# A change to a kernel

A Trainium2 kernel in Tile. Each change is traced through the code before it is run; then its result is given, and at the end why.

## The inputs

From the reference program:

~~~python
D_MODEL = 1024
BATCH = 1
SEQ = 1024
DEPTH = 1
CHUNK = 64
MIX_WIDTH = D_MODEL
CONV_WIDTH = MIX_WIDTH // 2
RET_WIDTH = MIX_WIDTH - CONV_WIDTH
RET_HEADS = 4
RET_HEAD_DIM = RET_WIDTH // RET_HEADS
CONV_KERNEL = 31
D_FF = 4 * D_MODEL
ROPE_BASE = 10000.0
EPS = 1e-6
IN_WIDTH = 2 * CONV_WIDTH + 4 * RET_WIDTH
kernel_name = "hybrid_conv_retention_encoder"
_first_inputs = setup_inputs
_narrow_inputs = setup_inputs
_drawn_inputs = setup_inputs
def setup_inputs(seed: int = 0) -> dict:
    key = jax.random.key(seed)
    ks = jax.random.split(key, 16)
    f32 = jnp.float32
    nrm = lambda k, shape, scale: jax.random.normal(k, shape, f32) * scale
    return {
        "x": nrm(ks[0], (BATCH, SEQ, D_MODEL), 1.0),
        "norm1_g": 1.0 + nrm(ks[1], (DEPTH, D_MODEL), 0.02),
        "w_in": nrm(ks[2], (DEPTH, D_MODEL, IN_WIDTH), D_MODEL ** -0.5),
        "conv_w": nrm(ks[3], (DEPTH, CONV_KERNEL, CONV_WIDTH), CONV_KERNEL ** -0.5),
        "conv_b": nrm(ks[4], (DEPTH, CONV_WIDTH), 0.02),
        "conv_ln_g": 1.0 + nrm(ks[5], (DEPTH, CONV_WIDTH), 0.02),
        "conv_ln_b": nrm(ks[6], (DEPTH, CONV_WIDTH), 0.02),
        "ret_norm_g": 1.0 + nrm(ks[7], (DEPTH, RET_WIDTH), 0.02),
        "w_out": nrm(ks[8], (DEPTH, MIX_WIDTH, D_MODEL), MIX_WIDTH ** -0.5),
        "norm2_g": 1.0 + nrm(ks[9], (DEPTH, D_MODEL), 0.02),
        "w_ff1": nrm(ks[10], (DEPTH, D_MODEL, D_FF), D_MODEL ** -0.5),
        "w_ff2": nrm(ks[11], (DEPTH, D_FF, D_MODEL), D_FF ** -0.5),
        "final_g": 1.0 + nrm(ks[12], (D_MODEL,), 0.02),
    }
def setup_inputs(seed=0):
    import zlib
    import numpy as np
    out = dict(_first_inputs(seed))
    spreads = {}
    factors = {'norm1_g': 2.859,
     'conv_b': 15.958,
     'conv_ln_g': 46.488,
     'conv_ln_b': 52.475,
     'ret_norm_g': 20.415,
     'norm2_g': 10.484,
     'final_g': 8.263}
    for name, (base, spread) in spreads.items():
        noise = np.random.default_rng([zlib.crc32(name.encode()), seed]).standard_normal(out[name].shape)
        drawn = base * np.exp(spread * noise) if base else spread * noise
        out[name] = __import__('jax').numpy.asarray(drawn.astype(out[name].dtype))
    for name, factor in factors.items():
        out[name] = (out[name] * factor).astype(out[name].dtype)
    return out
def setup_inputs(seed=0):
    out = dict(_narrow_inputs(seed))
    wider = {'conv_ln_g': 4.18, 'conv_ln_b': 3.82, 'ret_norm_g': 3.73, 'final_g': 3.23}
    for name, times in wider.items():
        mean = out[name].mean()
        out[name] = (mean + times * (out[name] - mean)).astype(out[name].dtype)
    return out
def setup_inputs(seed=0):
    import zlib
    import numpy as np
    out = dict(_drawn_inputs(seed))
    spreads = {}
    factors = {}
    for name, (base, spread) in spreads.items():
        noise = np.random.default_rng([zlib.crc32(name.encode()), seed]).standard_normal(out[name].shape)
        drawn = base * np.exp(spread * noise) if base else spread * noise
        out[name] = __import__('jax').numpy.asarray(drawn.astype(out[name].dtype))
    for name, factor in factors.items():
        out[name] = (out[name] * factor).astype(out[name].dtype)
    return out
~~~

## The kernel

This version passes the check below.

~~~python
from contextlib import ExitStack, contextmanager
import concourse.bass as bass
import concourse.tile as tile
from concourse import mybir
from concourse.masks import make_identity
from concourse._compat import with_exitstack
F32 = mybir.dt.float32
F32R = mybir.dt.float32r
BF16 = mybir.dt.bfloat16
AF = mybir.ActivationFunctionType
ALU = mybir.AluOpType
PSUM = bass.MemoryType.PSUM
P = 128
D = 1024
S = 1024
CW = 512
H = 4
KT = 31
PAD = KT - 1
CHUNK = 64
FF = 4096
EPS = 1e-6
ND = D // P
NB = S // P
NC = CW // P
NF = FF // P
HALF = 512
GB = 2
NG = NB // GB
WARM = 11
QUOTA = (4, 16, 11, 11, 13, 33, 22, 14)
@with_exitstack
def hybrid_layer_kernel(
    ctx: ExitStack,
    tc: tile.TileContext,
    x: bass.AP,
    x_cols: bass.AP,
    w_in: bass.AP,
    w_out: bass.AP,
    w1: bass.AP,
    w2: bass.AP,
    vecs: bass.AP,
    final_g: bass.AP,
    trig: bass.AP,
    decay: bass.AP,
    out: bass.AP,
):
    nc = tc.nc
    pool = lambda name, bufs, **kw: ctx.enter_context(tc.tile_pool(name=name, bufs=bufs, **kw))
    const = pool("const", 1)
    blkp = pool("blkp", NB)
    wp = pool("wp", 13)
    rawp = pool("rawp", 2)
    cp = pool("cp", 7)
    sp = pool("sp", 11)
    tiny = pool("tiny", 8)
    ps = pool("ps", 4, space=PSUM)
    pr = pool("pr", 4, space=PSUM)
    @contextmanager
    def background():
        kept = tc.cur_priority
        tc.cur_priority = kept + 1_000_000
        yield
        tc.cur_priority = kept
    ones = const.tile([P, P], F32, name="ones")
    nc.vector.memset(ones, 1.0)
    ident = const.tile([P, P], F32, name="ident")
    make_identity(nc, ident)
    mhalf = const.tile([P, H], F32, name="mhalf")
    nc.gpsimd.memset(mhalf, -0.5)
    eps1 = const.tile([P, 1], F32, name="eps1")
    nc.gpsimd.memset(eps1, EPS)
    minus1 = const.tile([P, 1], F32, name="minus1")
    nc.gpsimd.memset(minus1, -1.0)
    NV = vecs.shape[1]
    vec = const.tile([P, NV], F32, name="vec")
    o = 0
    cols = {}
    for nm, n in (("n1", ND), ("n2", ND), ("lg", NC), ("lb", NC), ("rg", NC), ("cb", NC), ("cw", NC * KT)):
        cols[nm] = o
        o += n
    col = lambda nm, i: vec[:, cols[nm] + i : cols[nm] + i + 1]
    trg = const.tile([P, 2, NB, 64], F32, name="trg")
    dec = const.tile([P, H * P + 2 * NB * H], F32, name="dec")
    mask = dec[:, 0 : H * P].rearrange("p (h t) -> p h t", h=H)
    vdec = dec[:, H * P : H * P + NB * H].rearrange("p (b h) -> p b h", b=NB)
    oeps = dec[:, H * P + NB * H :].rearrange("p (b h) -> p b h", b=NB)
    ordered = {mybir.EngineType.PE, mybir.EngineType.Activation, mybir.EngineType.DVE}
    def load_raw(src, spare=False):
        if spare:
            raw = cp.tile(list(src.shape), F32, tag="c", name="raw")
        else:
            raw = rawp.tile(list(src.shape), F32, tag="raw", name="raw")
        nc.sync.dma_start(raw, src)
        return raw
    def split_row(raw, w, i):
        nc.scalar.activation(w[:, 0, i], raw[:, i], AF.Copy)
        nc.vector.tensor_tensor(w[:, 1, i], raw[:, i], w[:, 0, i].bitcast(F32), ALU.subtract)
    def split(raw, scales):
        w = wp.tile([P, 2] + list(raw.shape[1:]), F32R, tag="w", name="w")
        for i in range(raw.shape[1]) if scales else [slice(None)]:
            if scales is None:
                split_row(raw, w, i)
            else:
                nc.scalar.activation(w[:, 0, i], raw[:, i], AF.Copy, scale=scales[i])
                nc.vector.scalar_tensor_tensor(
                    w[:, 1, i], raw[:, i], scales[i], w[:, 0, i].bitcast(F32), ALU.mult, ALU.subtract
                )
        return w
    def load_split(src, scales):
        return split(load_raw(src), scales)
    pe_log, tap_log = [], []
    def mm3(acc, lh, ll, rh, rl, first, last):
        nc.tensor.matmul(acc, lhsT=lh, rhs=rh, start=first, stop=False)
        nc.tensor.matmul(acc, lhsT=lh, rhs=rl, start=False, stop=False)
        pe_log.append(nc.tensor.matmul(acc, lhsT=ll, rhs=rh, start=False, stop=last))
    def rstd_of(var, scale, n=1):
        m = tiny.tile([P, H], F32, tag="m", name="m")
        nc.gpsimd.tensor_scalar(m[:, :n], var, scale, EPS, ALU.mult, ALU.add)
        r = tiny.tile([P, H], F32, tag="r", name="r")
        nc.gpsimd.tensor_tensor(r[:, :n], m[:, :n], mhalf[:, :n], ALU.pow)
        return r
    def mean_sq(src):
        tr = sp.tile([P, D], BF16, tag="s", name="trash")
        ss = tiny.tile([P, 1], F32, tag="ss1", name="ss")
        nc.scalar.activation(tr, src, AF.Square, scale=D**-0.5, accum_out=ss)
        return ss
    class Columns:
        def __init__(self):
            self.tiles = {}
        def new(self, h):
            for g in range(2):
                for k in range(2):
                    self.tiles[h, g, k] = wp.tile([P, 4, HALF], F32R, tag="w", name="cols")
        def quad(self, g, k, t):
            return self.tiles[t // 4, g, k][:, :, (t % 4) * P : (t % 4 + 1) * P]
        def block(self, d, k, t):
            return self.quad(d // 4, k, t)[:, d % 4]
        def half(self, d, k, h):
            return self.tiles[h, d // 4, k][:, d % 4]
    def columns_of(src, dst, t):
        if t % 4 == 0:
            dst.new(t // 4)
        for g in range(2):
            pt = pr.tile([P, 4, P], F32, tag="r", name="pt")
            for i in range(4):
                d = 4 * g + i
                nc.tensor.transpose(out=pt[:, i], in_=src[:, d * P : (d + 1) * P], identity=ident)
            split_evac(pt, dst.quad(g, 0, t), dst.quad(g, 1, t))
    def split_evac(src, hi, lo):
        nc.scalar.activation(hi, src, AF.Copy)
        nc.vector.tensor_tensor(lo, src, hi.bitcast(F32), ALU.subtract)
    blk = [blkp.tile([P, 2, CW], F32, tag="blk", name=f"blk{b}") for b in range(NB)]
    flat = lambda b: blk[b].rearrange("p n e -> p (n e)")
    hT = Columns()
    def chunk_w(c):
        return [load_split(w_in[c, i], None) for i in range(ND // 2)]
    def proj_tokens(w, b, acc, d, first, last):
        lh = hT.block(d, 0, b)
        ll = hT.block(d, 1, b)
        mm3(acc, lh, ll, w[d // 2][:, 0, d % 2], w[d // 2][:, 1, d % 2], first, last)
    def bank(i):
        if i % 2:
            return pr.tile([P, HALF], F32, tag="r", name="acc")
        return ps.tile([P, HALF], F32, tag="mm", name="acc")
    def proj_group(w, blocks, i=0):
        accs = [bank(i) for _ in blocks]
        for d in range(ND):
            for a, b in zip(accs, blocks):
                proj_tokens(w, b, a, d, d == 0, d == ND - 1)
        return accs
    r1 = {}
    def evac_v(b, acc):
        nc.vector.scalar_tensor_tensor(
            blk[b][:, 0].rearrange("p (h e) -> p h e", h=H),
            acc.rearrange("p (h e) -> p h e", h=H),
            r1[b],
            vdec[:, b].unsqueeze(2).broadcast_to([P, H, P]),
            ALU.mult,
            ALU.mult,
        )
    def split_cols(raw, dp, h):
        for i in range(2):
            split_col(raw, dp, h, i)
    def split_col(raw, dp, h, i):
        d = 2 * dp + i
        hi, lo = hT.half(d, 0, h), hT.half(d, 1, h)
        nc.scalar.activation(hi, raw[:, i], AF.Copy, scale=col("n1", d))
        nc.vector.scalar_tensor_tensor(lo, raw[:, i], col("n1", d), hi.bitcast(F32), ALU.mult, ALU.subtract)
    def stats(t):
        xt = cp.tile([P, D], F32, tag="c", name="xt")
        nc.sync.dma_start(xt, x[t * P : (t + 1) * P, :])
        r1[t] = const.tile([P, 1], F32, name=f"r1_{t}")
        m = tiny.tile([P, 1], F32, tag="nmr", name="m1")
        nc.gpsimd.tensor_tensor(m, mean_sq(xt), eps1, ALU.add)
        nc.gpsimd.tensor_tensor(r1[t], m, mhalf[:, 0:1], ALU.pow)
    def glu_accs(j):
        return [[bank(j) for _ in range(2)] for _ in range(2)]
    def glu_proj(w, j, accs, d, h):
        for q in range(2):
            lo = (2 * j + q) * P
            mm3(
                accs[q][h],
                w[d // 2][:, 0, d % 2, lo : lo + P],
                w[d // 2][:, 1, d % 2, lo : lo + P],
                hT.half(d, 0, h),
                hT.half(d, 1, h),
                d == 0,
                d == ND - 1,
            )
    glu, marks = [], []
    def glu_gate(accs):
        g = cp.tile([P, PAD + S], F32, tag="c", name="glu")
        nc.gpsimd.memset(g[:, 0:PAD], 0.0)
        for h in range(2):
            zg = sp.tile([P, HALF], F32, tag="s", name="zg")
            nc.vector.tensor_tensor(zg, accs[1][h], r1_row[h], ALU.mult)
            sg = sp.tile([P, HALF], F32, tag="s", name="sg")
            nc.scalar.activation(sg, zg, AF.Sigmoid)
            sr = sp.tile([P, HALF], F32, tag="s", name="sr")
            nc.gpsimd.tensor_tensor(sr, sg, r1_row[h], ALU.mult)
            nc.vector.tensor_tensor(g[:, PAD + h * HALF : PAD + (h + 1) * HALF], accs[0][h], sr, ALU.mult)
        glu.append(g)
        marks.append(len(pe_log))
    for h in range(2):
        hT.new(h)
    xc = [[cp.tile([P, 2, HALF], F32, tag="c", name="xcol") for _ in range(2)] for _ in range(ND // 2)]
    nc.sync.dma_start(vec, vecs)
    raws = [rawp.tile([P, 2, CW], F32, tag="raw", name="raw") for _ in range(ND // 2)]
    for i in range(2):
        nc.sync.dma_start(xc[0][0][:, i], x_cols[0, 0][:, i])
        nc.sync.dma_start(raws[0][:, i], w_in[1, 0][:, i])
    nc.sync.dma_start(xc[0][1], x_cols[0, 1])
    for i in range(1, ND // 2):
        nc.sync.dma_start(xc[i][0], x_cols[i, 0])
        nc.sync.dma_start(raws[i], w_in[1, i])
        nc.sync.dma_start(xc[i][1], x_cols[i, 1])
    w = []
    accs = glu_accs(0)
    with tc.manual_schedule(engines=ordered):
        idle = pr.tile([P, 4, P], F32, tag="r", name="idle")
        for i in range(WARM):
            nc.tensor.matmul(idle[:, i % 4], lhsT=ones, rhs=ones, start=True, stop=True)
        warm = tiny.tile([P, 1], F32, tag="ss1", name="warm")
        nc.scalar.activation(warm, mhalf[:, 0:1], AF.Square)
        for i in range(ND // 2):
            w.append(wp.tile([P, 2, 2, CW], F32R, tag="w", name="w"))
            for k in range(2):
                split_col(xc[i][0], i, 0, k)
                split_row(raws[i], w[i], k)
            split_cols(xc[i][1], i, 1)
            for h in range(2):
                for d in (2 * i, 2 * i + 1):
                    glu_proj(w, 0, accs, d, h)
    nc.sync.dma_start(dec, decay)
    for t in range(NB):
        stats(t)
    first, accs = accs, [[bank(1)], [bank(1)]]
    for d in range(ND):
        glu_proj(w, 1, accs, d, 0)
    r1_row = []
    for h in range(2):
        pb = pr.tile([P, 4, P], F32, tag="r", name="pb")
        for i in range(4):
            diag = sp.tile([P, P], F32, tag="s", name="diag")
            nc.gpsimd.tensor_scalar(diag, ident, r1[4 * h + i], None, ALU.mult)
            nc.tensor.matmul(pb[:, i], lhsT=ones, rhs=diag, start=True, stop=True)
        row = sp.tile([P, HALF], F32, tag="s", name="row")
        nc.scalar.activation(row, pb.rearrange("p i t -> p (i t)"), AF.Copy)
        r1_row.append(row)
    nc.sync.dma_start(trg, trig)
    glu_gate(first)
    wv = chunk_w(0)
    for q in range(2):
        accs[q].append(bank(1))
    for d in range(ND):
        glu_proj(w, 1, accs, d, 1)
    glu_gate(accs)
    def glu_tile(w, j):
        accs = glu_accs(j)
        for d in range(ND):
            for h in range(2):
                glu_proj(w, j, accs, d, h)
        return accs
    for g in range(NG):
        if g == NG - 1:
            w = chunk_w(2)
        pair = range(GB * g, GB * g + GB)
        for t, acc in zip(pair, proj_group(wv, pair, g)):
            evac_v(t, acc)
    marks.append(len(pe_log))
    for j in range(2):
        if j == 1:
            wk = chunk_w(3)
        glu_gate(glu_tile(w, j))
    ys = []
    with background():
        for c in range(NC):
            y = cp.tile([P, S], F32, tag="c", name="y")
            tap = lambda k: col("cw", c * KT + k)
            nc.scalar.activation(y, glu[c][:, 0:S], AF.Identity, bias=col("cb", c), scale=tap(0))
            for k in range(1, KT):
                tap_log.append(
                    nc.vector.scalar_tensor_tensor(y, glu[c][:, k : k + S], tap(k), y, ALU.mult, ALU.add)
                )
            ys.append(y)
    def rotary(b, acc, dst):
        a4 = acc.rearrange("p (h k f) -> p h k f", h=H, k=2)
        t1 = sp.tile([P, CW], F32, tag="s", name="t1")
        t2 = sp.tile([P, H, 2, 64], F32, tag="s", name="t2")
        cos = trg[:, 0, b].unsqueeze(1).broadcast_to([P, 2 * H, 64])
        sin = trg[:, 1, b].unsqueeze(1).broadcast_to([P, H, 64])
        nc.vector.scalar_tensor_tensor(
            t1.rearrange("p (k f) -> p k f", f=64), acc.rearrange("p (k f) -> p k f", f=64), r1[b], cos, ALU.mult, ALU.mult
        )
        for k in range(2):
            nc.vector.scalar_tensor_tensor(t2[:, :, k], a4[:, :, 1 - k], r1[b], sin, ALU.mult, ALU.mult)
        t14 = t1.rearrange("p (h k f) -> p h k f", h=H, k=2)
        d4 = dst.rearrange("p (h k f) -> p h k f", h=H, k=2)
        nc.vector.tensor_tensor(d4[:, :, 0], t14[:, :, 0], t2[:, :, 0], ALU.subtract)
        nc.vector.tensor_tensor(d4[:, :, 1], t14[:, :, 1], t2[:, :, 1], ALU.add)
    w = wk
    for g in range(2):
        if g == 1:
            wq = chunk_w(4)
        for b, acc in zip(range(4 * g, 4 * g + 4), proj_group(w, range(4 * g, 4 * g + 4), g)):
            rotary(b, acc, blk[b][:, 1])
    marks.append(len(pe_log))
    state = [None]
    pstate = pr.tile([P, H, P], F32, tag="r", name="pstate")
    def rotated(b, acc):
        qr = sp.tile([P, CW], F32, tag="s", name="qr")
        rotary(b, acc, qr)
        return qr
    def retention(b, qr):
        v = blk[b][:, 0].rearrange("p (h e) -> p h e", h=H)
        k = blk[b][:, 1].rearrange("p (h e) -> p h e", h=H)
        pk = pr.tile([P, H, P], F32, tag="r", name="pk")
        for h in range(H):
            nc.tensor.transpose(out=pk[:, h], in_=k[:, h], identity=ident)
        kT = sp.tile([P, H, P], F32, tag="s", name="kT")
        nc.scalar.activation(kT, pk, AF.Copy)
        pq = pr.tile([P, H, P], F32, tag="r", name="pq")
        for h in range(H):
            nc.tensor.transpose(out=pq[:, h], in_=qr[:, h * P : (h + 1) * P], identity=ident)
        qT = sp.tile([P, H, P], F32, tag="s", name="qT")
        nc.scalar.activation(qT, pq, AF.Copy)
        old = state[0]
        if b < NB - 1:
            for h in range(H):
                nc.tensor.matmul(
                    pstate[:, h], lhsT=k[:, h], rhs=v[:, h],
                    start=b == 0 and h == 0, stop=b == NB - 2, skip_group_check=True,
                )
            state[0] = sp.tile([P, H, P], F32, tag="s", name="state")
            nc.scalar.activation(state[0], pstate, AF.Copy)
        yield
        psc = pr.tile([P, H, P], F32, tag="r", name="psc")
        for h in range(H):
            nc.tensor.matmul(psc[:, h], lhsT=kT[:, h], rhs=qT[:, h], start=True, stop=True)
        sT = sp.tile([P, H, P], F32, tag="s", name="sT")
        nc.vector.tensor_tensor(sT, psc, mask, ALU.mult)
        yield
        po = pr.tile([P, H, P], F32, tag="r", name="po")
        for h in range(H):
            nc.tensor.matmul(po[:, h], lhsT=sT[:, h], rhs=v[:, h], start=True, stop=old is None)
            if old is not None:
                nc.tensor.matmul(po[:, h], lhsT=qT[:, h], rhs=old[:, h], start=False, stop=True)
        ss = tiny.tile([P, H], F32, tag="ss", name="sso")
        tr = sp.tile([P, H, P], BF16, tag="s", name="trash")
        for h in range(H):
            nc.scalar.activation(tr[:, h], po[:, h], AF.Square, scale=P**-0.5, accum_out=ss[:, h : h + 1])
        m = tiny.tile([P, H], F32, tag="m", name="mo")
        nc.gpsimd.tensor_tensor(m, ss, oeps[:, b], ALU.add)
        r = tiny.tile([P, H], F32, tag="r", name="ro")
        nc.gpsimd.tensor_tensor(r, m, mhalf, ALU.pow)
        for h in range(H):
            nc.scalar.activation(v[:, h], po[:, h], AF.Copy, scale=r[:, h : h + 1])
        yield
    def retain(waiting):
        runs = [retention(b, qr) for b, qr in waiting]
        for _ in range(3):
            for run in runs:
                next(run)
    waiting = []
    for g in range(NG):
        if g == NG - 1:
            wg = chunk_w(5)
        blocks = range(GB * g, GB * g + GB)
        accs = proj_group(wq, blocks)
        retain(waiting)
        waiting = [(b, rotated(b, acc)) for b, acc in zip(blocks, accs)]
    marks.append(len(pe_log))
    def load_wo(first, scales):
        return [
            load_split(w_out[first + c].unsqueeze(1), [col("rg", c)] if scales else None) for c in range(NC)
        ]
    def out_proj(wo, mh, ml):
        accs = []
        for n in range(2):
            acc = ps.tile([P, HALF], F32, tag="mm", name="acc")
            for c in range(NC):
                mm3(
                    acc, mh[:, c], ml[:, c],
                    wo[c][:, 0, 0, n * HALF : (n + 1) * HALF],
                    wo[c][:, 1, 0, n * HALF : (n + 1) * HALF],
                    c == 0, c == NC - 1,
                )
            accs.append(acc)
        return accs
    def split_tiles(src):
        mh = sp.tile([P, NC, P], F32R, tag="s", name="mh")
        ml = sp.tile([P, NC, P], F32R, tag="s", name="ml")
        split_evac(src, mh, ml)
        return mh, ml
    def ret_side(b):
        xr = [sp.tile([P, HALF], F32, tag="s", name="xr") for _ in range(2)]
        for n in range(2):
            nc.sync.dma_start(xr[n], x[b * P : (b + 1) * P, n * HALF : (n + 1) * HALF])
        pt = pr.tile([P, NC, P], F32, tag="r", name="pt")
        for c in range(NC):
            nc.tensor.transpose(out=pt[:, c], in_=blk[b][:, 0, c * P : (c + 1) * P], identity=ident)
        return split_tiles(pt), xr
    rsides = {}
    for g in range(NG):
        if g == NG - 1:
            wo = load_wo(NC, True)
        blocks = range(GB * g, GB * g + GB)
        accs = proj_group(wg, blocks)
        retain(waiting)
        waiting = []
        for b, acc in zip(blocks, accs):
            sg = sp.tile([P, CW], F32, tag="s", name="sg")
            nc.scalar.activation(sg, acc, AF.Silu, scale=r1[b])
            nc.vector.tensor_tensor(blk[b][:, 0], blk[b][:, 0], sg, ALU.mult)
            if b in (4, 5):
                rsides[b - 4] = ret_side(b - 4)
    normed, sides = {}, {}
    def conv_norm(b):
        py = pr.tile([P, NC, P], F32, tag="r", name="py")
        for c in range(NC):
            nc.tensor.transpose(out=py[:, c], in_=ys[c][:, b * P : (b + 1) * P], identity=ident)
        st = tiny.tile([P, 6], F32, tag="st", name="st")
        nc.vector.bn_stats(st, py.rearrange("p c e -> p (c e)"))
        mv = tiny.tile([P, 2], F32, tag="mv", name="mv")
        nc.vector.bn_aggr(mv, st)
        r = rstd_of(mv[:, 1:2], 1.0)
        yn = sp.tile([P, CW], F32, tag="s", name="yn")
        nmr = tiny.tile([P, 1], F32, tag="nmr", name="nmr")
        nc.gpsimd.tensor_scalar(nmr, mv[:, 0:1], r[:, 0:1], -1.0, ALU.mult, ALU.mult)
        nc.scalar.activation(
            yn, py.rearrange("p c e -> p (c e)"), AF.Identity, bias=nmr[:, 0:1], scale=r[:, 0:1]
        )
        normed[b] = yn
    def conv_side(b):
        yn = normed.pop(b)
        pt = pr.tile([P, NC, P], F32, tag="r", name="pt")
        for c in range(NC):
            nc.tensor.transpose(out=pt[:, c], in_=yn[:, c * P : (c + 1) * P], identity=ident)
        a = sp.tile([P, NC, P], F32, tag="s", name="a")
        for c in range(NC):
            nc.scalar.activation(a[:, c], pt[:, c], AF.Silu, bias=col("lb", c), scale=col("lg", c))
        sides[b] = split_tiles(a)
    marks.append(len(pe_log))
    for b in range(NB):
        if b + 2 < NB:
            rsides[b + 2] = ret_side(b + 2)
        if b == NB - 2:
            woa = load_wo(0, False)
        if b >= NB - 3:
            conv_norm(b - (NB - 3))
        if b >= NB - 2:
            conv_side(b - (NB - 2))
        (mh, ml), xr = rsides.pop(b)
        for n, acc in enumerate(out_proj(wo, mh, ml)):
            nc.vector.tensor_tensor(blk[b][:, n], acc, xr[n], ALU.add)
    marks.append(len(pe_log))
    i = 0
    for (a, b), n in zip(zip(marks, marks[1:]), QUOTA):
        for j in range(n):
            if i < len(tap_log):
                pe = pe_log[min(a + (b - a) * j // n, len(pe_log) - 1)]
                tc.add_manual_dep(
                    tap_log[i].ins if hasattr(tap_log[i], "ins") else tap_log[i],
                    (pe.ins if hasattr(pe, "ins") else pe).name,
                    mybir.DependencyInfo(mybir.DependencyClass.NoSync, mybir.DependencyReason.DATA),
                    reason="VectorE's time goes to the matmuls first",
                )
            i += 1
    h2T = Columns()
    r2 = {}
    for b in range(NB):
        if b + 3 < NB:
            conv_norm(b + 3)
        if b + 2 < NB:
            conv_side(b + 2)
        if b >= 1:
            columns_of(flat(b - 1), h2T, b - 1)
        for n, acc in enumerate(out_proj(woa, *sides.pop(b))):
            nc.vector.tensor_tensor(blk[b][:, n], acc, blk[b][:, n], ALU.add)
        r2[b] = const.tile([P, 1], F32, name=f"r2_{b}")
        m = tiny.tile([P, 1], F32, tag="nmr", name="m2")
        nc.gpsimd.tensor_tensor(m, mean_sq(flat(b)), eps1, ALU.add)
        nc.gpsimd.tensor_tensor(r2[b], m, minus1, ALU.pow)
    hid = {}
    def load_split1(f):
        return split(load_raw(w1[f]), [col("n2", d) for d in range(ND)])
    def ff1_half(f, w, h):
        acc = pr.tile([P, HALF], F32, tag="r", name="acc1")
        for d in range(ND):
            mm3(
                acc, w[:, 0, d], w[:, 1, d],
                h2T.half(d, 0, h),
                h2T.half(d, 1, h),
                d == 0, d == ND - 1,
            )
        rl = sp.tile([P, HALF], F32, tag="s", name="rl")
        nc.scalar.activation(rl, acc, AF.Relu)
        sq = sp.tile([P, HALF], F32, tag="s", name="sq")
        nc.vector.scalar_tensor_tensor(sq, acc, 0.0, rl, ALU.max, ALU.mult)
        hi, lo = hid[f]
        sl = slice(h * HALF, (h + 1) * HALF)
        split_evac(sq, hi[:, sl], lo[:, sl])
    def new_hid(f):
        hid[f] = (
            cp.tile([P, S], F32R, tag="c", name="hid_h"),
            cp.tile([P, S], F32R, tag="c", name="hid_l"),
        )
    def ff1(f):
        w = load_split1(f)
        new_hid(f)
        for h in range(2):
            ff1_half(f, w, h)
    fg = [sp.tile([P, HALF], F32, tag="s", name="fg") for _ in range(2)]
    for n in range(2):
        nc.sync.dma_start(fg[n], final_g[n * HALF : (n + 1) * HALF].partition_broadcast(P))
    def ff2_piece(w, fs, b, lo, hi):
        acc = ps.tile([P, hi - lo], F32, tag="mm", name="acc2")
        for i, f in enumerate(fs):
            h, l = hid[f]
            mm3(
                acc, h[:, b * P : (b + 1) * P], l[:, b * P : (b + 1) * P],
                w[i][:, 0, 0, lo:hi],
                w[i][:, 1, 0, lo:hi],
                i == 0, i == len(fs) - 1,
            )
        xb = flat(b)[:, lo:hi]
        nc.vector.scalar_tensor_tensor(xb, acc, r2[b], xb, ALU.mult, ALU.add)
        return xb
    def w2_of(fs):
        return [load_split(w2[f].unsqueeze(1), None) for f in fs]
    def ff2(fs):
        w = w2_of(fs)
        for b in range(NB):
            for n in range(2):
                ff2_piece(w, fs, b, n * HALF, (n + 1) * HALF)
    def store(b, r, gained=None, halves=(1, 0)):
        for n in halves:
            ot = sp.tile([P, HALF], F32, tag="s", name="ot")
            if gained is None:
                nc.vector.scalar_tensor_tensor(ot, blk[b][:, n], r, fg[n], ALU.mult, ALU.mult)
            elif n:
                nc.vector.tensor_scalar(ot, gained[n], r, None, ALU.mult)
            else:
                nc.scalar.activation(ot, gained[n], AF.Copy, scale=r)
            nc.sync.dma_start(out[b * P : (b + 1) * P, n * HALF : (n + 1) * HALF], ot)
    def ff2_last(fs):
        w = w2_of(fs)
        rs = []
        for b in range(NB):
            last = b == NB - 1
            cuts = [0, HALF, D - HALF // 2, D] if last else [0, HALF, D]
            var = eps1
            for i, (lo, hi) in enumerate(zip(cuts, cuts[1:])):
                xb = ff2_piece(w, fs, b, lo, hi)
                tr = sp.tile([P, HALF], BF16, tag="s", name="trash")
                ss = tiny.tile([P, 1], F32, tag="ss1", name="ss")
                nc.scalar.activation(tr[:, : hi - lo], xb, AF.Square, scale=D**-0.5, accum_out=ss)
                more = tiny.tile([P, 1], F32, tag="nmr", name="var")
                nc.gpsimd.tensor_tensor(more, var, ss, ALU.add)
                var = more
                if i == 0 and b > 0:
                    store(b - 1, rs[b - 1], halves=(1,) if last else (1, 0))
                if last and i == 0:
                    gained = [sp.tile([P, HALF], F32, tag="s", name="gained") for _ in range(2)]
                    nc.gpsimd.tensor_tensor(gained[0], xb, fg[0], ALU.mult)
            r = tiny.tile([P, 1], F32, tag="r1", name="r")
            nc.gpsimd.tensor_tensor(r, var, mhalf[:, 0:1], ALU.pow)
            rs.append(r)
        store(NB - 2, rs[NB - 2], halves=(0,))
        nc.vector.tensor_tensor(gained[1], blk[NB - 1][:, 1], fg[1], ALU.mult)
        store(NB - 1, r, gained)
    ws = [load_split1(f) for f in range(2)]
    for f in range(2):
        new_hid(f)
    for h in range(2):
        for f in range(2):
            ff1_half(f, ws[f], h)
            if h == 0:
                if f == 0:
                    columns_of(flat(NB - 1), h2T, NB - 1)
    cuts = [0] + list(range(3, NF - 3, 2)) + [NF - 3, NF]
    groups = [list(range(a, b)) for a, b in zip(cuts, cuts[1:])]
    for f in groups[0][2:]:
        ff1(f)
    for i, fs in enumerate(groups[:-1]):
        nxt = groups[i + 1]
        if i > 0:
            ff1(nxt[0])
        ff2(fs)
        for f in nxt[i > 0 :]:
            ff1(f)
    ff2_last(groups[-1])
def _constants():
    import numpy as np
    e = -np.arange(0, P, 2, dtype=np.float64) / P
    inv = (10000.0**e).astype(np.float32)
    ang = (np.arange(S, dtype=np.float32)[:, None] * inv[None, :]).astype(np.float32).astype(np.float64)
    trig = np.stack([np.cos(ang), np.sin(ang)]).astype(np.float32)
    trig = trig.reshape(2, NB, P, 64).transpose(2, 0, 1, 3)
    lg = np.log(1.0 - 2.0 ** (-5.0 - np.arange(H)))
    i = np.arange(P, dtype=np.float64)
    s, t = i[:, None], i[None, :]
    d = np.where(s // CHUNK == t // CHUNK, np.abs(t - s), t - s)
    seen = (s // CHUNK) <= (t // CHUNK)
    dec = np.zeros((P, H * P + 2 * NB * H))
    for h in range(H):
        dec[:, h * P : (h + 1) * P] = np.where(seen, np.exp(lg[h] * (d - (t - s))), 0.0)
        for b in range(NB):
            dec[:, H * P + b * H + h] = np.exp(lg[h] * (P - 1 - i - P * b))
            dec[:, H * P + (NB + b) * H + h] = EPS * P * np.exp(-2.0 * lg[h] * (P * (b - 1) + i + 1))
    return np.ascontiguousarray(trig), dec.astype(np.float32)
def kernel(x, norm1_g, w_in, conv_w, conv_b, conv_ln_g, conv_ln_b, ret_norm_g, w_out, norm2_g, w_ff1, w_ff2, final_g):
    import numpy as np
    import concourse.bacc as bacc
    from concourse.bass_utils import run_bass_kernel_spmd as run
    pcol = lambda v: np.asarray(v).reshape(-1, P).T
    wi = np.asarray(w_in)[0]
    q0 = 2 * CW
    chunks = [wi[:, q0 + 2 * CW : q0 + 3 * CW]]
    for c in range(2):
        for_a = [wi[:, (2 * c + j) * P : (2 * c + j + 1) * P] for j in range(2)]
        for_g = [wi[:, CW + (2 * c + j) * P : CW + (2 * c + j + 1) * P] for j in range(2)]
        chunks.append(np.concatenate([for_a[0], for_g[0], for_a[1], for_g[1]], axis=1))
    chunks += [wi[:, q0 + CW : q0 + 2 * CW], wi[:, q0 : q0 + CW], wi[:, q0 + 3 * CW : q0 + 4 * CW]]
    trig, decay = _constants()
    cw = np.asarray(conv_w)[0].T.reshape(NC, P, KT).transpose(1, 0, 2).reshape(P, NC * KT)
    arrays = {
        "x": np.asarray(x)[0],
        "x_cols": np.asarray(x)[0].reshape(2, HALF, ND // 2, 2, P).transpose(2, 0, 4, 3, 1),
        "w_in": np.stack(chunks).reshape(6, ND // 2, 2, P, CW).transpose(0, 1, 3, 2, 4),
        "w_out": np.asarray(w_out)[0].reshape(2 * NC, P, D),
        "w1": np.asarray(w_ff1)[0].reshape(ND, P, NF, P).transpose(2, 1, 0, 3),
        "w2": np.asarray(w_ff2)[0].reshape(NF, P, D),
        "vecs": np.concatenate(
            [pcol(norm1_g), pcol(norm2_g), pcol(conv_ln_g), pcol(conv_ln_b), pcol(ret_norm_g), pcol(conv_b), cw], axis=1
        ),
        "final_g": np.asarray(final_g),
        "trig": trig,
        "decay": decay,
    }
    nc = bacc.Bacc("TRN2", target_bir_lowering=False, num_devices=1)
    ins, args = {}, []
    for name, a in arrays.items():
        a = np.ascontiguousarray(a)
        ins[f"in_{name}_dram"] = a
        args.append(nc.dram_tensor(f"in_{name}_dram", a.shape, mybir.dt.from_np(a.dtype), kind="ExternalInput").ap())
    args.append(nc.dram_tensor("out_0_dram", (S, D), F32, kind="ExternalOutput").ap())
    with tile.TileContext(nc) as tc:
        hybrid_layer_kernel(tc, *args)
    r = run(nc, [ins], core_ids=[0])
    return r.results[0]["out_0_dram"].reshape(1, S, D)
~~~

## The check

Each version is built for the chip and then run in the instruction-level simulator with its race detector on. The run must end, and the outputs must be finite and agree with the reference within bounds. A version can fail by a data race, a semaphore race, a deadlock, NaN or inf, wrong values, a read of memory that it has not written, or a refusal by the build. The simulator fills memory that was never written with NaN and refuses most reads of bytes that still belong to an earlier tile. Tile gives a tile its slot at its first write; tiles of one tag take their slots in the order in which the code first writes them, while other ready work may be reordered; a deadlock over slots is found when the kernel is built.

## Change 1, to the kernel above

~~~diff
--- before.py
+++ after.py
@@ -29,6 +29,7 @@
 NG = NB // GB
 WARM = 11
 QUOTA = (4, 16, 11, 11, 13, 33, 22, 14)
+NPAIR = NF // 2
 @with_exitstack
 def hybrid_layer_kernel(
     ctx: ExitStack,
@@ -54,6 +55,9 @@
     cp = pool("cp", 7)
     sp = pool("sp", 11)
     tiny = pool("tiny", 8)
+    xd = pool("xd", 1, space=bass.MemoryType.DRAM)
+    tabs_scope = tc.tile_pool(name="tabs", bufs=1)
+    tabs = tabs_scope.__enter__()
     ps = pool("ps", 4, space=PSUM)
     pr = pool("pr", 4, space=PSUM)
     @contextmanager
@@ -70,8 +74,6 @@
     nc.gpsimd.memset(mhalf, -0.5)
     eps1 = const.tile([P, 1], F32, name="eps1")
     nc.gpsimd.memset(eps1, EPS)
-    minus1 = const.tile([P, 1], F32, name="minus1")
-    nc.gpsimd.memset(minus1, -1.0)
     NV = vecs.shape[1]
     vec = const.tile([P, NV], F32, name="vec")
     o = 0
@@ -80,8 +82,8 @@
         cols[nm] = o
         o += n
     col = lambda nm, i: vec[:, cols[nm] + i : cols[nm] + i + 1]
-    trg = const.tile([P, 2, NB, 64], F32, name="trg")
-    dec = const.tile([P, H * P + 2 * NB * H], F32, name="dec")
+    trg = tabs.tile([P, 2, NB, 64], F32, name="trg")
+    dec = tabs.tile([P, H * P + 2 * NB * H], F32, name="dec")
     mask = dec[:, 0 : H * P].rearrange("p (h t) -> p h t", h=H)
     vdec = dec[:, H * P : H * P + NB * H].rearrange("p (b h) -> p b h", b=NB)
     oeps = dec[:, H * P + NB * H :].rearrange("p (b h) -> p b h", b=NB)
@@ -110,10 +112,11 @@
     def load_split(src, scales):
         return split(load_raw(src), scales)
     pe_log, tap_log = [], []
-    def mm3(acc, lh, ll, rh, rl, first, last):
-        nc.tensor.matmul(acc, lhsT=lh, rhs=rh, start=first, stop=False)
-        nc.tensor.matmul(acc, lhsT=lh, rhs=rl, start=False, stop=False)
-        pe_log.append(nc.tensor.matmul(acc, lhsT=ll, rhs=rh, start=False, stop=last))
+    def mm3(acc, lh, ll, rh, rl, first, last, loose=False):
+        kw = dict(skip_group_check=True) if loose else {}
+        nc.tensor.matmul(acc, lhsT=lh, rhs=rh, start=first, stop=False, **kw)
+        nc.tensor.matmul(acc, lhsT=lh, rhs=rl, start=False, stop=False, **kw)
+        pe_log.append(nc.tensor.matmul(acc, lhsT=ll, rhs=rh, start=False, stop=last, **kw))
     def rstd_of(var, scale, n=1):
         m = tiny.tile([P, H], F32, tag="m", name="m")
         nc.gpsimd.tensor_scalar(m[:, :n], var, scale, EPS, ALU.mult, ALU.add)
@@ -487,73 +490,274 @@
                     reason="VectorE's time goes to the matmuls first",
                 )
             i += 1
-    h2T = Columns()
-    r2 = {}
+    h2, stash = {}, {}
+    for j in range(2):
+        for k in range(2):
+            stash[k, j] = xd.tile([P, 4, HALF], F32, name=f"stash{k}{j}")
+    n2row = cp.tile([P, D], F32, tag="c", name="n2row")
+    for g in range(2):
+        pb = pr.tile([P, 4, P], F32, tag="r", name="pb")
+        for i in range(4):
+            diag = sp.tile([P, P], F32, tag="s", name="diag")
+            nc.gpsimd.tensor_scalar(diag, ident, col("n2", 4 * g + i), None, ALU.mult)
+            nc.tensor.matmul(pb[:, i], lhsT=ones, rhs=diag, start=True, stop=True)
+        nc.scalar.activation(n2row[:, g * HALF : (g + 1) * HALF], pb.rearrange("p i t -> p (i t)"), AF.Copy)
+    def normed_columns(b, r):
+        xn = cp.tile([P, D], F32, tag="c", name="xn")
+        nc.vector.scalar_tensor_tensor(xn, flat(b), r, n2row, ALU.mult, ALU.mult)
+        j, t = divmod(b, 4)
+        cols = slice(t * P, (t + 1) * P)
+        for k in range(2):
+            if t == 0:
+                h2[k, j] = [wp.tile([P, 4, HALF], F32R, tag="w", name="h2") for _ in range(2)]
+            pt = pr.tile([P, 4, P], F32, tag="r", name="pt")
+            for i in range(4):
+                d = 4 * k + i
+                nc.tensor.transpose(out=pt[:, i], in_=xn[:, d * P : (d + 1) * P], identity=ident)
+            split_evac(pt, h2[k, j][0][:, :, cols], h2[k, j][1][:, :, cols])
+            full = sp.tile([P, 4, P], F32, tag="s", name="full")
+            nc.scalar.activation(full, pt, AF.Copy)
+            nc.sync.dma_start(stash[k, j][:, :, cols], full)
+    rn = {}
     for b in range(NB):
         if b + 3 < NB:
             conv_norm(b + 3)
         if b + 2 < NB:
             conv_side(b + 2)
         if b >= 1:
-            columns_of(flat(b - 1), h2T, b - 1)
+            normed_columns(b - 1, rn.pop(b - 1))
         for n, acc in enumerate(out_proj(woa, *sides.pop(b))):
             nc.vector.tensor_tensor(blk[b][:, n], acc, blk[b][:, n], ALU.add)
-        r2[b] = const.tile([P, 1], F32, name=f"r2_{b}")
         m = tiny.tile([P, 1], F32, tag="nmr", name="m2")
         nc.gpsimd.tensor_tensor(m, mean_sq(flat(b)), eps1, ALU.add)
-        nc.gpsimd.tensor_tensor(r2[b], m, minus1, ALU.pow)
-    hid = {}
-    def load_split1(f):
-        return split(load_raw(w1[f]), [col("n2", d) for d in range(ND)])
-    def ff1_half(f, w, h):
-        acc = pr.tile([P, HALF], F32, tag="r", name="acc1")
-        for d in range(ND):
-            mm3(
-                acc, w[:, 0, d], w[:, 1, d],
-                h2T.half(d, 0, h),
-                h2T.half(d, 1, h),
-                d == 0, d == ND - 1,
-            )
+        rn[b] = tiny.tile([P, 1], F32, tag="r1", name="rn")
+        nc.gpsimd.tensor_tensor(rn[b], m, mhalf[:, 0:1], ALU.pow)
+    tabs_scope.__exit__(None, None, None)
+    hx = pool("hx", 1)
+    NAMES = ("M1", "M2", "M6", "M5", "M7", "M3", "M4")
+    def sums_of(new, a11, a12, a21, a22):
+        s = [new(i) for i in range(4)]
+        nc.vector.tensor_tensor(s[0], a21, a22, ALU.add)
+        nc.vector.tensor_tensor(s[1], s[0], a11, ALU.subtract)
+        nc.vector.tensor_tensor(s[2], a11, a21, ALU.subtract)
+        nc.vector.tensor_tensor(s[3], a12, s[1], ALU.subtract)
+        return s
+    def load_pair(p):
+        raw = []
+        for i in range(2):
+            r = rawp.tile([P, ND, P], F32, tag="raw", name="raw")
+            nc.sync.dma_start(r, w1[2 * p + i])
+            raw.append(r)
+        return raw
+    def split_pairs(raw):
+        hi = cp.tile(list(raw.shape), F32R, tag="c", name="w1h")
+        lo = cp.tile(list(raw.shape), F32R, tag="c", name="w1l")
+        split_evac(raw, hi, lo)
+        return hi, lo
+    def prep_pair(p):
+        raw = [r.rearrange("p (k d) f -> p k d f", k=2) for r in load_pair(p)]
+        ops = {}
+        hi, lo = split_pairs(raw[0])
+        for k, nm in enumerate(("M1", "M2")):
+            ops[nm] = hi[:, k], lo[:, k]
+        t12 = cp.tile([P, 2, 4, P], F32, tag="c", name="t12")
+        t34 = cp.tile([P, 2, 4, P], F32, tag="c", name="t34")
+        sums_of(lambda i: (t12 if i < 2 else t34)[:, i % 2], raw[0][:, 0], raw[0][:, 1], raw[1][:, 0], raw[1][:, 1])
+        a22 = [sp.tile([P, 4, P], F32R, tag="s", name="a22") for _ in range(2)]
+        split_evac(raw[1][:, 1], *a22)
+        ops["M4"] = a22
+        for t, names in ((t12, ("M5", "M6")), (t34, ("M7", "M3"))):
+            hi, lo = split_pairs(t)
+            for k, nm in enumerate(names):
+                ops[nm] = hi[:, k], lo[:, k]
+        return ops
+    xs = {}
+    def keep(p, name, t):
+        nc.sync.dma_start(xs[p][name], t)
+    def square(src, rl=None):
+        t = sp.tile([P, HALF], F32, tag="s", name="hid")
+        if rl is None:
+            rl = src
+        nc.vector.scalar_tensor_tensor(t, src, 0.0, rl, ALU.max, ALU.mult)
+        return t
+    def relu(acc):
         rl = sp.tile([P, HALF], F32, tag="s", name="rl")
         nc.scalar.activation(rl, acc, AF.Relu)
-        sq = sp.tile([P, HALF], F32, tag="s", name="sq")
-        nc.vector.scalar_tensor_tensor(sq, acc, 0.0, rl, ALU.max, ALU.mult)
-        hi, lo = hid[f]
-        sl = slice(h * HALF, (h + 1) * HALF)
-        split_evac(sq, hi[:, sl], lo[:, sl])
-    def new_hid(f):
-        hid[f] = (
-            cp.tile([P, S], F32R, tag="c", name="hid_h"),
-            cp.tile([P, S], F32R, tag="c", name="hid_l"),
-        )
-    def ff1(f):
-        w = load_split1(f)
-        new_hid(f)
-        for h in range(2):
-            ff1_half(f, w, h)
+        return rl
+    def keep_operands(p, c11, c12, c21, c22):
+        s = sums_of(lambda i: sp.tile([P, HALF], F32, tag="s", name="xsum"), c11, c21, c12, c22)
+        for name, t in zip(("M1", "M2", "M6", "M5", "M7", "M3", "M4"), (c11, c21, s[1], s[0], s[2], s[3], c22)):
+            keep(p, name, t)
+    def new_operands(p):
+        u, s = divmod(p, 2)
+        if p == NPAIR - 1:
+            return
+        if s == 0:
+            n = 1 if p == NPAIR - 2 else 2
+            for name in NAMES:
+                xs[u, name] = xd.tile([P, n, HALF], F32, name=f"x{u}{name}")
+        xs[p] = {name: xs[u, name][:, s] for name in NAMES}
+    def plain_pair(p):
+        w = [split_pairs(r) for r in load_pair(p)]
+        yield
+        c = {}
+        for i in range(2):
+            for j in range(2):
+                acc = bank(i + j)
+                for d in range(ND):
+                    k, e = divmod(d, 4)
+                    mm3(acc, w[i][0][:, d], w[i][1][:, d], h2[k, j][0][:, e], h2[k, j][1][:, e], d == 0, d == ND - 1)
+                c[i, j] = square(acc, relu(acc))
+        keep_operands(p, c[0, 0], c[0, 1], c[1, 0], c[1, 1])
+    def strassen_pair(p, a, b):
+        def product(acc, name, first, last):
+            for d in range(4):
+                mm3(
+                    acc, a[name][0][:, d], a[name][1][:, d], b[name][0][:, d], b[name][1][:, d],
+                    first and d == 0, last and d == 3, loose=True,
+                )
+        def copy(acc):
+            t = sp.tile([P, HALF], F32, tag="s", name="part")
+            nc.scalar.activation(t, acc, AF.Copy)
+            return t
+        def plus(acc, t):
+            nc.vector.tensor_tensor(t, acc, t, ALU.add)
+            return t
+        pa = ps.tile([P, HALF], F32, tag="mm", name="pa")
+        product(pa, "M1", True, False)
+        m1 = copy(pa)
+        pb = pr.tile([P, HALF], F32, tag="r", name="pb")
+        product(pb, "M2", True, True)
+        c11 = square(plus(pb, m1))
+        product(pa, "M6", False, False)
+        u2 = copy(pa)
+        pb = pr.tile([P, HALF], F32, tag="r", name="pb")
+        product(pb, "M5", True, False)
+        m5 = copy(pb)
+        product(pa, "M7", False, False)
+        c22 = square(plus(pa, m5))
+        product(pb, "M3", False, True)
+        c12 = square(plus(pb, u2))
+        product(pa, "M4", False, True)
+        c21 = square(pa, relu(pa))
+        if p < NPAIR - 1:
+            keep_operands(p, c11, c12, c21, c22)
+        else:
+            for i, row in enumerate(((c11, c12), (c21, c22))):
+                for j, t in enumerate(row):
+                    nc.sync.dma_start(last_hid[i][:, j * HALF : (j + 1) * HALF], t)
+    last_hid = [xd.tile([P, S], F32, name=f"hid{i}") for i in range(2)]
+    for p in range(NPAIR):
+        new_operands(p)
+    plain = plain_pair(0)
+    next(plain)
+    normed_columns(NB - 1, rn.pop(NB - 1))
+    def column_tile(dt, name):
+        return wp.tile([P, 4, HALF], dt, tag="w", name=name)
+    def split_columns(t):
+        hl = [column_tile(F32R, "t") for _ in range(2)]
+        split_evac(t, *hl)
+        return hl
+    for _ in plain:
+        pass
+    bf = {}
+    for k, j in ((0, 0), (0, 1), (1, 1), (1, 0)):
+        bf[k, j] = column_tile(F32, "bf")
+        nc.sync.dma_start(bf[k, j], stash[k, j])
+        if (k, j) == (0, 1):
+            t1 = bf[0, 0]
+            nc.vector.tensor_tensor(t1, bf[0, 1], t1, ALU.subtract)
+            hb = {"M1": h2[0, 0], "M2": h2[1, 0], "M3": h2[1, 1], "M5": split_columns(t1)}
+        elif (k, j) == (1, 1):
+            t2 = t1
+            nc.vector.tensor_tensor(t2, bf[1, 1], t1, ALU.subtract)
+            hb["M6"] = split_columns(t2)
+            t3 = bf[0, 1]
+            nc.vector.tensor_tensor(t3, bf[1, 1], t3, ALU.subtract)
+            hb["M7"] = split_columns(t3)
+    t4 = bf[1, 0]
+    nc.vector.tensor_tensor(t4, t4, t2, ALU.subtract)
+    hb["M4"] = [column_tile(F32R, "t"), hx.tile([P, 4, HALF], F32R, name="tx")]
+    split_evac(t4, *hb["M4"])
+    for p in range(1, NPAIR):
+        strassen_pair(p, prep_pair(p), hb)
+    units = [(2 * u, 2 * u + 1) for u in range(NPAIR // 2 - 1)] + [(NPAIR - 2,)]
+    groups = [units[i : i + 2] for i in range(0, len(units), 2)]
+    add_to = {
+        "M1": ("a", [(0, 0)]),
+        "M5": ("b", [(1, 1)]),
+        "M6": ("a", [(0, 1)]),
+        "M3": ("b", [(0, 1)]),
+        "M7": ("a", [(1, 1)]),
+        "M2": ("c", [(0, 0)]),
+        "M4": ("a", [(1, 0)]),
+    }
+    FIRST, LAST = ("M1", "M5", "M2"), ("M4", "M3", "M2")
+    def split_unit(src, n):
+        w = wp.tile([P, 2, n, HALF], F32R, tag="w", name="w")
+        split_evac(src, w[:, 0], w[:, 1])
+        return w
+    def ff2_group(group):
+        raws, sums, acc = {}, {}, {}
+        for name in ("M1", "M5", "M6", "M3", "M7", "M2", "M4"):
+            lane, dst = add_to[name]
+            if name in FIRST:
+                pl, tag = (ps, "mm") if lane == "a" else (pr, "r")
+                acc[lane] = [pl.tile([P, HALF], F32, tag=tag, name="acc2") for _ in range(4)]
+            for i, unit in enumerate(group):
+                n = len(unit)
+                if name == "M1":
+                    raws[i] = [wp.tile([P, n, D], F32, tag="w", name="w2raw") for _ in range(2)]
+                    for k in range(2):
+                        for s, p in enumerate(unit):
+                            nc.sync.dma_start(raws[i][k][:, s], w2[2 * p + k])
+                y = lambda k, j: raws[i][k][:, :, j * HALF : (j + 1) * HALF]
+                new = lambda: cp.tile([P, n, HALF], F32, tag="c", name="ysum")
+                if name == "M5":
+                    sums[i] = new()
+                    nc.vector.tensor_tensor(sums[i], y(0, 1), y(0, 0), ALU.subtract)
+                elif name == "M6":
+                    nc.vector.tensor_tensor(sums[i], y(1, 1), sums[i], ALU.subtract)
+                elif name == "M7":
+                    t3 = new()
+                    nc.vector.tensor_tensor(t3, y(1, 1), y(0, 1), ALU.subtract)
+                elif name == "M4":
+                    nc.vector.tensor_tensor(sums[i], y(1, 0), sums[i], ALU.subtract)
+                src = {"M1": lambda: y(0, 0), "M2": lambda: y(1, 0), "M3": lambda: y(1, 1), "M7": lambda: t3}
+                yw = split_unit(src.get(name, lambda: sums[i])(), n)
+                xr = rawp.tile([P, n, HALF], F32, tag="raw", name="xr")
+                nc.sync.dma_start(xr, xs[unit[0] // 2, name])
+                xw = split_unit(xr, n)
+                for s in range(n):
+                    for r in range(4):
+                        mm3(
+                            acc[lane][r],
+                            xw[:, 0, s, r * P : (r + 1) * P], xw[:, 1, s, r * P : (r + 1) * P],
+                            yw[:, 0, s], yw[:, 1, s],
+                            name in FIRST and i == 0 and s == 0,
+                            name in LAST and i == len(group) - 1 and s == n - 1,
+                            loose=True,
+                        )
+            for i, j in dst:
+                for r in range(4):
+                    t = blk[4 * i + r][:, j]
+                    nc.vector.tensor_tensor(t, acc[lane][r], t, ALU.add)
+    for group in groups:
+        ff2_group(group)
     fg = [sp.tile([P, HALF], F32, tag="s", name="fg") for _ in range(2)]
     for n in range(2):
         nc.sync.dma_start(fg[n], final_g[n * HALF : (n + 1) * HALF].partition_broadcast(P))
-    def ff2_piece(w, fs, b, lo, hi):
+    def ff2_piece(w, x, b, lo, hi):
         acc = ps.tile([P, hi - lo], F32, tag="mm", name="acc2")
-        for i, f in enumerate(fs):
-            h, l = hid[f]
+        for i in range(2):
             mm3(
-                acc, h[:, b * P : (b + 1) * P], l[:, b * P : (b + 1) * P],
-                w[i][:, 0, 0, lo:hi],
-                w[i][:, 1, 0, lo:hi],
-                i == 0, i == len(fs) - 1,
+                acc, x[i][:, 0, 0, b * P : (b + 1) * P], x[i][:, 1, 0, b * P : (b + 1) * P],
+                w[i][:, 0, 0, lo:hi], w[i][:, 1, 0, lo:hi],
+                i == 0, i == 1,
             )
         xb = flat(b)[:, lo:hi]
-        nc.vector.scalar_tensor_tensor(xb, acc, r2[b], xb, ALU.mult, ALU.add)
+        nc.vector.tensor_tensor(xb, acc, xb, ALU.add)
         return xb
-    def w2_of(fs):
-        return [load_split(w2[f].unsqueeze(1), None) for f in fs]
-    def ff2(fs):
-        w = w2_of(fs)
-        for b in range(NB):
-            for n in range(2):
-                ff2_piece(w, fs, b, n * HALF, (n + 1) * HALF)
     def store(b, r, gained=None, halves=(1, 0)):
         for n in halves:
             ot = sp.tile([P, HALF], F32, tag="s", name="ot")
@@ -564,15 +768,16 @@
             else:
                 nc.scalar.activation(ot, gained[n], AF.Copy, scale=r)
             nc.sync.dma_start(out[b * P : (b + 1) * P, n * HALF : (n + 1) * HALF], ot)
-    def ff2_last(fs):
-        w = w2_of(fs)
+    def ff2_last():
+        w = [load_split(w2[NF - 2 + i].unsqueeze(1), None) for i in range(2)]
+        x = [load_split(last_hid[i].unsqueeze(1), None) for i in range(2)]
         rs = []
         for b in range(NB):
             last = b == NB - 1
             cuts = [0, HALF, D - HALF // 2, D] if last else [0, HALF, D]
             var = eps1
             for i, (lo, hi) in enumerate(zip(cuts, cuts[1:])):
-                xb = ff2_piece(w, fs, b, lo, hi)
+                xb = ff2_piece(w, x, b, lo, hi)
                 tr = sp.tile([P, HALF], BF16, tag="s", name="trash")
                 ss = tiny.tile([P, 1], F32, tag="ss1", name="ss")
                 nc.scalar.activation(tr[:, : hi - lo], xb, AF.Square, scale=D**-0.5, accum_out=ss)
@@ -590,27 +795,7 @@
         store(NB - 2, rs[NB - 2], halves=(0,))
         nc.vector.tensor_tensor(gained[1], blk[NB - 1][:, 1], fg[1], ALU.mult)
         store(NB - 1, r, gained)
-    ws = [load_split1(f) for f in range(2)]
-    for f in range(2):
-        new_hid(f)
-    for h in range(2):
-        for f in range(2):
-            ff1_half(f, ws[f], h)
-            if h == 0:
-                if f == 0:
-                    columns_of(flat(NB - 1), h2T, NB - 1)
-    cuts = [0] + list(range(3, NF - 3, 2)) + [NF - 3, NF]
-    groups = [list(range(a, b)) for a, b in zip(cuts, cuts[1:])]
-    for f in groups[0][2:]:
-        ff1(f)
-    for i, fs in enumerate(groups[:-1]):
-        nxt = groups[i + 1]
-        if i > 0:
-            ff1(nxt[0])
-        ff2(fs)
-        for f in nxt[i > 0 :]:
-            ff1(f)
-    ff2_last(groups[-1])
+    ff2_last()
 def _constants():
     import numpy as np
     e = -np.arange(0, P, 2, dtype=np.float64) / P
~~~

### Trace

1. The diff in order.
 - `NPAIR = 16`.
 - New DRAM pool `xd`, and new SBUF pool `tabs` for `trg` and `dec`. `minus1` goes.
 - `mm3` gains `loose`.
 - `h2T` is replaced by `h2` (tag "w" of `wp`) plus DRAM `stash`. `n2row` and `xn` use tag "c", `full` uses tag "s", and `rn` replaces `r2`.
 - `tabs` is closed and `hx` (one tile) is opened.
 - FF1 becomes one plain pair plus 15 seven-product pairs. Their column sums come from `column_tile` (tag "w").
 - FF2 becomes `ff2_group` over stored operands, then `ff2_last` on pair 15.
 - `wp` stays `pool("wp", 13)`.

2. Space: is there room for `hx`? With 32-byte padding per tile:
 - cp 7×4224 = 29568, wp 13×8192 = 106496, rawp 8192, sp 11×2048 = 22528, blk 8×4096 = 32768. Together 199552.
 - const: ones 512, ident 512, vec 640, mhalf and eps1 64, eight `r1` tiles 256. Together 1984.
 - tiny: 8 tags × 8 × 32 = 2048.
 - The sum is 203584. Adding `tabs` at 6400 gives 209984; adding `hx` at 8192 instead gives 211776.
 - The Trainium skill gives about 208 KiB usable, which is 212992. It fits by about 1,200 bytes, because `tabs_scope.__exit__` precedes `hx = pool("hx", 1)`. The last readers of `mask`, `oeps` and `trg` come before that exit.

3. `normed_columns`: is the scale right? `rn` is `m ** -0.5` and `n2row` holds norm2_g along the free axis, from ones times diag. The old code applied `m ** -1` after the squared relu, which is the same quantity. The FF1 weights lose their `n2` scale accordingly, so the algebra agrees.

4. cp and sp around the second out-projection.
 - cp: four `y`, `n2row` and `xn` make six of seven. The `glu` tiles are gone once the taps finish, and `conv_norm(0)` already needs those taps.
 - sp at a middle trip: `sides` b and b+1 hold 4, the two `yn` hold 2, `a` holds 1 and the new `mh`/`ml` hold 2. That is 9 of 11, and `full` drains by DMA. No cycle appears.

5. wp during the same loop. `woa` holds 4 slots and `h2` takes 4 at b=1 (block 0) and 4 more at b=5 (block 4). That is 12 of 13, so it fits. After the last `out_proj`, `woa` is released, leaving the 8 `h2` tiles.

6. The seven-product identity in FF1.
 - `sums_of` gives S1=A21+A22, S2=S1−A11, S3=A11−A21, S4=A12−S2.
 - `hb` takes T1=B12−B11, T2=B22−T1, T3=B22−B12 and M4's operand B21−T2.
 - `pa` goes M1, +M6, +M7, +M4. `pb` goes M5, +M3.
 - C11=M1+M2, C12=M1+M6+M5+M3, C22=M1+M6+M7+M5, C21=M1+M6+M7+M4. All four are correct with M4's sign flipped.
 - Each bank is read between matmuls by tracked instructions, and the skill's PSUM page allows a synchronised read of a partial sum.

7. Do the operands of step 6 fit in `wp`? The lines are `bf[k, j] = column_tile(F32, "bf")` and `hl = [column_tile(F32R, "t") for _ in range(2)]`. Each is [P,4,512] of 4 bytes, 8192 bytes, one slot.
 - Kept for all strassen pairs: `h2[0,0]`, `h2[1,0]`, `h2[1,1]`, two tiles each, 6 slots. `h2[0,1]` has its last reader in the plain pair, so its 2 slots come back.
 - Trip (0,0): `bf00`, 7.
 - Trip (0,1): `bf01`, 8. T1 is written in place in `bf00`, and its split takes 2 slots: 10.
 - Trip (1,1): `bf11`, 11. T2 is written in place in `bf00`, and its split takes 2: 13, full.
 - T3 is then written in place in `bf01` by `nc.vector.tensor_tensor(t3, bf[1, 1], t3, ALU.subtract)`. That is the last read of `bf11`, so the count returns to 12.
 - `hb["M7"] = split_columns(t3)`: the `hi` tile takes slot 13. The `lo` tile needs a fourteenth.

8. Can anything be released before that `lo` write?
 - `bf01` holds T3, which `nc.vector.tensor_tensor(lo, src, hi.bitcast(F32), ALU.subtract)` itself reads.
 - `bf00` holds T2, which is still read by `nc.vector.tensor_tensor(t4, t4, t2, ALU.subtract)`. That line needs `bf[1, 0]`, whose first write comes after `lo` under the same tag and needs a slot as well.
 - The six `h2` tiles and the T1 and T2 splits are read by `strassen_pair(p, prep_pair(p), hb)` up to p=15, and each pair also reads `hb["M7"]`, both halves.
 - So every one of the 13 holders waits, directly or through later work, on the tile that waits for a slot.

9. Could the count be too strict, say through `hx`? `hx` serves only `name="tx"`, M4's low half, and is written after T4. Even past M7, with `bf01` back, the six `h2` tiles, six split tiles and T2 make 13, and `bf[1, 0]` would be the fourteenth. The same shortage appears twice, on any schedule.

10. The remaining places, briefly.
 - FF2 operands: `keep_operands` passes c11, c21, c12, c22, which is the right transpose for tokens by features. Lanes a, b and c add M1; M1+M6; M1+M6+M7; and so on, to the right quarters of `blk`.
 - Units cover pairs 0 to 14, and `ff2_last` covers 15 with `w2[30]` and `w2[31]`.
 - Every `xs` tile has its own name in `xd` and is stored before it is loaded.
 - No vector operation in `plus` or `square` takes two PSUM inputs.

11. Weighing. The arithmetic, the space and the DRAM traffic hold. The slot count of tag "w" does not: 14 tiles must be live at once in 13 slots while T3 is split, and again when `bf[1, 0]` is loaded. The demand follows from data dependences and from slots that go in the order of first writes, so no reordering helps. The forecast is a deadlock over slots in `wp`, found when the kernel is built, before any value is computed.

Verdict before the run: it deadlocks (chance of passing: 4 in 100).

### Result

The version deadlocked.

~~~text
DeadlockException: Deadlock detected!
Tile t_3688 (needed by I-3690, InstTensorTensor from kernel.py::155) is waiting for a slot of tag 'w' of pool 'wp' (bufs=13); all of that tag's slots are held by bf_3670, bf_3672, h2_2931, h2_2932, h2_2943, h2_2944, h2_3282, h2_3283, t_3675, t_3676, t_3682, t_3683, t_3687.
Tile raw_3994 (needed by I-3995, InstDMACopy from kernel.py::549) is waiting for a slot of tag 'raw' (without tag= or offset=, a tile's tag is its name) of pool 'rawp' (bufs=2); all of that tag's slots are held by raw_3847, raw_3992.
Tile w1l_3997 (needed by I-3999, InstTensorTensor from kernel.py::155) is waiting for a slot of tag 'c' of pool 'cp' (bufs=7); all of that tag's slots are held by w1h_3720, w1h_3863, w1h_3867, w1h_3996, w1l_3721, w1l_3864, w1l_3868.
If the tiles on a line above must be live at the same time, raise bufs= for their tag or give some of them another tag.
  line 854, in kernel: with tile.TileContext(nc) as tc:
~~~

## Trying a fix

Steps 7 and 8 found it: `t_3688` is the `lo` tile of the T3 split, the fourteenth of tag "w". The 13 listed holders are T3 and T2 (`bf`), six `h2` tiles and five `t` tiles. The waits on `raw_3994` and `w1l_3997` follow from it.

~~~diff
--- before.py
+++ after.py
@@ -655,29 +655,25 @@
     def column_tile(dt, name):
         return wp.tile([P, 4, HALF], dt, tag="w", name=name)
-    def split_columns(t):
-        hl = [column_tile(F32R, "t") for _ in range(2)]
-        split_evac(t, *hl)
-        return hl
     for _ in plain:
         pass
-    bf = {}
-    for k, j in ((0, 0), (0, 1), (1, 1), (1, 0)):
-        bf[k, j] = column_tile(F32, "bf")
-        nc.sync.dma_start(bf[k, j], stash[k, j])
-        if (k, j) == (0, 1):
-            t1 = bf[0, 0]
-            nc.vector.tensor_tensor(t1, bf[0, 1], t1, ALU.subtract)
-            hb = {"M1": h2[0, 0], "M2": h2[1, 0], "M3": h2[1, 1], "M5": split_columns(t1)}
-        elif (k, j) == (1, 1):
-            t2 = t1
-            nc.vector.tensor_tensor(t2, bf[1, 1], t1, ALU.subtract)
-            hb["M6"] = split_columns(t2)
-            t3 = bf[0, 1]
-            nc.vector.tensor_tensor(t3, bf[1, 1], t3, ALU.subtract)
-            hb["M7"] = split_columns(t3)
-    t4 = bf[1, 0]
-    nc.vector.tensor_tensor(t4, t4, t2, ALU.subtract)
+    hb = {"M1": h2[0, 0], "M2": h2[1, 0], "M3": h2[1, 1]}
+    for name in ("M5", "M6", "M7"):
+        hb[name] = [column_tile(F32R, "t") for _ in range(2)]
     hb["M4"] = [column_tile(F32R, "t"), hx.tile([P, 4, HALF], F32R, name="tx")]
-    split_evac(t4, *hb["M4"])
+    for e in range(2):
+        part = slice(2 * e, 2 * e + 2)
+        bf = {}
+        for k, j in ((0, 0), (0, 1), (1, 1), (1, 0)):
+            bf[k, j] = cp.tile([P, 2, HALF], F32, tag="c", name="bf")
+            nc.sync.dma_start(bf[k, j], stash[k, j][:, part])
+        for name, left, right in (
+            ("M5", (0, 1), (0, 0)),
+            ("M6", (1, 1), (0, 0)),
+            ("M7", (1, 1), (0, 1)),
+            ("M4", (1, 0), (0, 0)),
+        ):
+            t = bf[right]
+            nc.vector.tensor_tensor(t, bf[left], t, ALU.subtract)
+            split_evac(t, hb[name][0][:, part], hb[name][1][:, part])
     for p in range(1, NPAIR):
         strassen_pair(p, prep_pair(p), hb)
~~~

Tag "w" now holds only six `h2` and seven `t` tiles, exactly 13, with `tx` in `hx`. The sums pass through tag "c" in halves of 4096 bytes, within its 4216-byte tiles; four of seven slots serve one half, and the plain pair's tiles leave without needing later ones. Space is unchanged. The exact fit of "w" is safe once `h2[0, 1]` is released. Remaining risk lies in FF2 and in numeric bounds, which no run has yet reached. Chance of passing: 82 in 100.

The patched version passed the check.

The run confirms, in the build, that 13 slots suffice once the sums pass through tag "c", and, on the simulator, not on a chip, that FF2 and the values hold. The patch cures the fault for the check. All seven products stay. It gives up whole-block loads: eight half loads replace four, and they queue for seven `cp` slots behind the plain pair's four tiles. Raising `bufs` to 14 would not do, as about 1,200 bytes remain and a slot takes 8192.

## Why change 1 failed

The deciding rule is that a tile keeps its slot until its last access; the message shows it for these slots. No holder could leave before the low half of T3 was written, so no order of the work could help. Before the change, tag "w" kept eight column tiles (`h2T`) through FF1, and raw sources came in through `rawp`, so no source of a split into tag "w" sat in that tag itself.

On a chip. The build stops while the instructions are being ordered, so no program exists and nothing reaches a chip.

The trace in hindsight. Steps 7 and 8 decided it, and they hold. Step 2's 211776 bytes against about 208 KiB and step 5's 12 slots come out the same when recounted. Step 9's second shortage, with `bf[1, 0]` the fourteenth, was not run, since the build stopped at the first; the patched version lacks it, as all four blocks go through tag "c". Step 2 leaned on the usable SBUF size from the Trainium skill. The FF1 arithmetic of step 6 and the FF2 arithmetic of step 10 could not be tested in the failing version. They ran in the patched one, with the sums formed in halves, and its outputs agreed with the reference within bounds.

To carry over. When a change keeps derived operands for a whole later loop in one pool tag, count the live tiles at each first write, including the source that the split itself still reads. One spare tile in another pool helps only if it is first written at or before the point where the count exceeds `bufs`, or if its first write and the work that then frees a slot can run while the tile at that point still waits. Otherwise, raise `bufs` where the space allows it, or keep the sources in another tag that has room for them.
